# A change to a kernel

A Trainium2 kernel in Tile. Each change is traced through the code before it is run; then its result is given, and at the end why.

## The inputs

From the reference program:

~~~python
D_MODEL = 1024
BATCH = 1
SEQ = 4096
DEPTH = 1
DEC_BATCH = 8
DEC_SEQ = 8
PAST_LEN = 4096
PAGE_SIZE = 128
HEAD_DIM = 64
ATTN_HEADS = D_MODEL // 128
KV_HEADS = max(1, ATTN_HEADS // 4)
Q_PER_KV = ATTN_HEADS // KV_HEADS
ATTN_DIM = ATTN_HEADS * HEAD_DIM
KV_DIM = KV_HEADS * HEAD_DIM
WINDOW = 128
ATTN_BLOCK = WINDOW
MEM_HEADS = 4
MEM_DIM = MEM_HEADS * HEAD_DIM
N_MEM = 256
CONV_DIM = D_MODEL - ATTN_DIM - MEM_DIM
CONV_W = 3
CONV_BUF = CONV_W - 1
MIX_DIM = CONV_DIM + ATTN_DIM + MEM_DIM
IN_DIM = 4 * CONV_DIM + 2 * ATTN_DIM + 2 * KV_DIM + 2 * MEM_DIM
RMS_EPS = 1e-6
kernel_name = "hymba_conv_swa_sink_memxattn_step"
_drawn_inputs = setup_inputs
def setup_inputs(seed: int = 0) -> dict:
    key = jax.random.key(seed)
    ks = jax.random.split(key, 20)
    f32 = jnp.float32
    nrm = lambda k, shp, sc: jax.random.normal(k, shp, f32) * sc
    return {
        "x_prompt": nrm(ks[0], (BATCH, SEQ, D_MODEL), 1.0),
        "x_sample": nrm(ks[1], (DEC_BATCH, DEC_SEQ, D_MODEL), 1.0),
        "mem_prompt": nrm(ks[2], (BATCH, N_MEM, D_MODEL), 1.0),
        "cache_win_k": nrm(ks[3], (DEPTH, DEC_BATCH, WINDOW, KV_HEADS, HEAD_DIM), 1.0),
        "cache_win_v": nrm(ks[4], (DEPTH, DEC_BATCH, WINDOW, KV_HEADS, HEAD_DIM), 1.0),
        "state_conv": nrm(ks[5], (DEPTH, DEC_BATCH, CONV_BUF, CONV_DIM), 1.0),
        "cache_mem_k": nrm(ks[6], (DEPTH, DEC_BATCH, N_MEM, MEM_HEADS, HEAD_DIM), 1.0),
        "cache_mem_v": nrm(ks[7], (DEPTH, DEC_BATCH, N_MEM, MEM_HEADS, HEAD_DIM), 1.0),
        "norm_pre": 1.0 + nrm(ks[8], (DEPTH, D_MODEL), 0.05),
        "norm_post": 1.0 + nrm(ks[9], (DEPTH, D_MODEL), 0.05),
        "norm_mem": 1.0 + nrm(ks[10], (DEPTH, D_MODEL), 0.05),
        "w_in": nrm(ks[11], (DEPTH, D_MODEL, IN_DIM), D_MODEL ** -0.5),
        "conv_w": nrm(ks[12], (DEPTH, CONV_W, CONV_DIM), CONV_W ** -0.5),
        "attn_sinks": nrm(ks[13], (DEPTH, ATTN_HEADS), 0.5),
        "w_mem_kv": nrm(ks[14], (DEPTH, D_MODEL, 2 * MEM_DIM), D_MODEL ** -0.5),
        "w_out": nrm(ks[15], (DEPTH, MIX_DIM, D_MODEL), MIX_DIM ** -0.5),
    }
def setup_inputs(seed=0):
    import zlib
    import numpy as np
    out = dict(_drawn_inputs(seed))
    spreads = {}
    factors = {'attn_sinks': 8.0}
    for name, (base, spread) in spreads.items():
        noise = np.random.default_rng([zlib.crc32(name.encode()), seed]).standard_normal(out[name].shape)
        drawn = base * np.exp(spread * noise) if base else spread * noise
        out[name] = jnp.asarray(drawn.astype(out[name].dtype))
    for name, factor in factors.items():
        out[name] = (out[name] * factor).astype(out[name].dtype)
    return out
~~~

## The kernel

This version passes the check below. Parts that the changes do not touch are left out, as marked.

~~~python
from contextlib import ExitStack
import concourse.bass as bass
import concourse.tile as tile
from concourse import mybir
from concourse.masks import make_identity
from concourse._compat import with_exitstack
F32 = mybir.dt.float32
F32R = mybir.dt.float32r
U8 = mybir.dt.uint8
AF = mybir.ActivationFunctionType
ALU = mybir.AluOpType
AX = mybir.AxisListType
P = 128
D = 1024
KT = D // P
HD = 64
NS = 64
NB = 8
N0 = 256
NC = 384
NCH = 11
EPS = 1e-6
SCALE = 0.125
NEG = -3.0e38
def chunk_tokens(c):
    return N0 if c == 0 else NC
def chunk_start(c):
    return 0 if c == 0 else N0 + (c - 1) * NC
def f(ap):
    return ap.bitcast(F32)
@with_exitstack
def hybrid_layer(ctx: ExitStack, tc: tile.TileContext, a: dict):
    nc = tc.nc
    TE, V, S, G, DMA = nc.tensor, nc.vector, nc.scalar, nc.gpsimd, nc.sync
    const = ctx.enter_context(tc.tile_pool(name="const", bufs=1))
    wpool = ctx.enter_context(tc.tile_pool(name="wpool", bufs=12))
    rawpool = ctx.enter_context(tc.tile_pool(name="rawpool", bufs=2))
    tiny = ctx.enter_context(tc.tile_pool(name="tiny", bufs=4))
    ps = ctx.enter_context(tc.tile_pool(name="ps", bufs=1, space=bass.MemoryType.PSUM))
    proj = ctx.enter_context(ExitStack())
    hpool = proj.enter_context(tc.tile_pool(name="hpool", bufs=20, side="right"))
    xpool = proj.enter_context(tc.tile_pool(name="xpool", bufs=2, side="right"))
    def psum(tag, name):
        return ps.tile([P, 512], F32, tag=tag, name=name, bufs={"z": 3, "s": 2, "t": 2}.get(tag, 1))
    ident = const.tile([P, P], F32, name="ident")
    make_identity(nc, ident)
    ones = const.tile([P, 1], F32, name="ones")
    V.memset(ones, 1.0)
    mhalf = const.tile([P, 4], F32, name="mhalf")
    G.memset(mhalf, -0.5)
    gpre = const.tile([P, KT], F32, name="gpre")
    gmem = const.tile([P, KT], F32, name="gmem")
    convw = const.tile([P, 2, 3], F32, name="convw")
    sink = const.tile([P, 8], F32, name="sink")
    nsink = const.tile([P, 8], F32, name="nsink")
    wmask = const.tile([P, 2, P], U8, name="wmask")
    zs = const.tile([P, 14, NS], F32, name="zs")
    mix_s = const.tile([P, 8, NS], F32, name="mix_s")
    rowd = [tc.dram_tile([chunk_tokens(c) + (NS if c == 0 else 0)], F32, name=f"rowd{c}") for c in range(NCH)]
    mixd = [tc.dram_tile([P, 8, chunk_tokens(c)], F32, name=f"mixd{c}") for c in range(NCH)]
    def split(hi, lo, src, hi_engine=S):
        if hi_engine is S:
            S.copy(hi, src)
        else:
            hi_engine.tensor_copy(hi, src)
        V.tensor_tensor(lo, src, f(hi), op=ALU.subtract)
    def load_weight(src, name, rawpool=rawpool):
        w = wpool.tile([P, 2, 1024], F32R, tag="w", name=name)
        for i in range(2):
            cs = slice(512 * i, 512 * i + 512)
            raw = rawpool.tile([P, 512], F32, tag="raw", name=f"{name}r{i}")
            DMA.dma_start(raw, src[:, cs])
            split(w[:, 0, cs], w[:, 1, cs], raw)
        return w
    def prep_load(c, ph):
        ns = NS if c == 0 else 0
        n = ns + chunk_tokens(c)
        xh = []
        for half in range(2):
            t = xpool.tile([P, 4, NC], F32, tag="x", name=f"x{ph}_{c}_{half}")
            src = a["xt0"] if c == 0 else a["xt"][c - 1]
            DMA.dma_start(t[:, :, :n], src[:, 4 * half : 4 * half + 4, :])
            xh.append(t)
        return [xh[k // 4][:, k % 4, :n] for k in range(KT)]
    def col_blocks(c):
        if c == 0:
            return [(32, 0, NS), (0, NS, P), (1, NS + P, P)]
        return [(2 + 3 * (c - 1) + i, i * P, P) for i in range(3)]
    class Prep:
        def __init__(self, c, ph, sqpool=None):
            self.c, self.ph, self.sqpool = c, ph, sqpool
            self.n = (NS if c == 0 else 0) + chunk_tokens(c)
            self.h = []
        def load(self):
            self.x = prep_load(self.c, self.ph)
        def squares(self, ks):
            c, n, x, sqpool = self.c, self.n, self.x, self.sqpool
            for k in ks:
                if k == 0:
                    self.acc = sqpool.tile([P, NC], F32, tag="acc", name=f"acc{c}", bufs=1)
                    S.activation(self.acc[:, :n], x[k], AF.Square)
                else:
                    sq = sqpool.tile([P, NC], F32, tag="sq", name=f"sq{c}_{k}")
                    S.activation(sq[:, :n], x[k], AF.Square)
                    add = V if c == 0 else G
                    add.tensor_tensor(self.acc[:, :n], self.acc[:, :n], sq[:, :n], op=ALU.add)
        def stats(self):
            c = self.c
            ss = psum("z", f"ss{c}")
            blocks = [(off, P) for off in range(0, self.n, P)]
            for i, (off, w) in enumerate(blocks):
                TE.matmul(ss[:w, i : i + 1], self.acc[:, off : off + w], ones, start=True, stop=True)
            self.rms(None, blocks, ss)
        def rms(self, ss, blocks, whole=None):
            c = self.c
            ms = tiny.tile([P, 4], F32, tag="ms", name=f"ms{c}")
            r = tiny.tile([P, 4], F32, tag="r", name=f"r{c}", bufs=2)
            nb = self.n // P
            if whole is not None:
                V.tensor_scalar(ms[:, :nb], whole[:, :nb], 1.0 / D, EPS, op0=ALU.mult, op1=ALU.add)
            else:
                for i, (off, w) in enumerate(blocks):
                    V.tensor_scalar(ms[:w, i : i + 1], ss[i][:w, 0:1], 1.0 / D, EPS, op0=ALU.mult, op1=ALU.add)
            G.tensor_tensor(r[:, :nb], ms[:, :nb], mhalf[:, :nb], op=ALU.pow)
            if len(blocks) > nb:
                G.tensor_tensor(r[:NS, nb : nb + 1], ms[:NS, nb : nb + 1], mhalf[:NS, 0:1], op=ALU.pow)
            DMA.dma_start(rowd[c][self.n % P : self.n].rearrange("(b p) -> p b", p=P), r[:, : self.n // P],
                          allow_slow_non_contiguous=True)
            if c == 0:
                DMA.dma_start(rowd[c][0:NS].rearrange("(p b) -> p b", b=1), r[:NS, self.n // P : self.n // P + 1],
                              allow_slow_non_contiguous=True)
            self.r, self.blocks = r, blocks
        def spread(self):
            if self.c == 0 and self.sqpool is not None:
                self.rb = psum("s", f"rb{self.ph}_{self.c}")
                for i, (off, w) in enumerate(self.blocks):
                    TE.matmul(self.rb[:, off : off + w], self.r[:w, i : i + 1].to_broadcast([w, P]), ident[:w, :w], start=True, stop=True)
            else:
                self.rb = xpool.tile([P, NC], F32, tag="rb", name=f"rb{self.ph}_{self.c}", bufs=1)
                DMA.dma_start(self.rb[:, : self.n], rowd[self.c].partition_broadcast(P))
        def scale(self, ks):
            for k in ks:
                V.scalar_tensor_tensor(self.x[k], self.x[k], gpre[:, k : k + 1], self.rb[:, : self.n], op0=ALU.mult, op1=ALU.mult)
        def split(self, ks):
            n = self.n
            for k in ks:
                hi = hpool.tile([P, NC], F32R, tag="h", name=f"hi{self.ph}_{self.c}_{k}")
                lo = hpool.tile([P, NC], F32R, tag="h", name=f"lo{self.ph}_{self.c}_{k}")
                split(hi[:, :n], lo[:, :n], self.x[k])
                self.h.append((hi[:, :n], lo[:, :n]))
        def rest(self, sqpool):
            n = self.n
            blocks = [(off, P) for off in range(NS, n, P)] + [(0, NS)]
            ss = [psum("z", f"ss0_{i}") for i in range(len(blocks))]
            for k in range(KT):
                sq = sqpool.tile([P, NC], F32, tag="sq", name=f"sq0_{k}", bufs=4)
                if k % 2 == 0:
                    S.activation(sq[:, :n], self.x[k], AF.Square)
                else:
                    V.tensor_tensor(sq[:, :n], self.x[k], self.x[k], op=ALU.mult)
                for i, (off, w) in enumerate(blocks):
                    TE.matmul(ss[i][:w, 0:1], sq[:, off : off + w], ones, start=k == 0, stop=k == KT - 1)
            self.rms(ss, blocks)
            self.spread()
            for k in range(KT):
                self.scale([k])
                self.split([k])
    class Pipe:
        def __init__(self):
            self.waiting, self.new, self.first, self.second, self.third = [], [], [], [], []
        def add(self, unit):
            self.waiting.append(unit)
        def start(self):
            self.third, self.second = self.second, self.first
            for u in self.second:
                next(u)
            self.first, self.new = self.new, []
            if self.waiting:
                self.new = [self.waiting.pop(0)]
                next(self.new[0])
        def advance(self):
            for u in self.third:
                next(u, None)
            self.third = []
        def drain(self):
            while self.waiting or self.new or self.first or self.second or self.third:
                self.start()
                self.advance()
    def project(h, w, n, name, mid=None):
        z = psum("z", name)
        i = 0
        for k in range(KT):
            if k == KT // 2 and mid is not None:
                mid()
            whi = w[:, 0, k * P : (k + 1) * P]
            wlo = w[:, 1, k * P : (k + 1) * P]
            for l, r in ((whi, h[k][0]), (whi, h[k][1]), (wlo, h[k][0])):
                TE.matmul(z[:, :n], l, r, start=i == 0, stop=i == 3 * KT - 1)
                i += 1
        return z
    def silu_gate(dst, z, n):
        S.activation(dst, z[:, :n], AF.Tanh, scale=0.5)
        V.scalar_tensor_tensor(dst, dst, 1.0, z[:, :n], op0=ALU.add, op1=ALU.mult)
    def stack_q(q0, q1, z, n):
        S.copy(q0[0:64, :n], z[0:64, :n])
        S.copy(q1[64:128, :n], z[64:128, :n])
        V.tensor_tensor(q0[64:128, :n], z[0:64, :n], f(q0[0:64, :n]), op=ALU.subtract)
        V.tensor_tensor(q1[0:64, :n], z[64:128, :n], f(q1[64:128, :n]), op=ALU.subtract)
    with ExitStack() as px:
        cp = px.enter_context(tc.tile_pool(name="conv", bufs=2))
        sqp = px.enter_context(tc.tile_pool(name="sq", bufs=2))
        prep = Prep(0, "x", sqp)
        prep.load()
        with tc.tile_pool(name="first", bufs=12) as first:
            wx = [load_weight(a["w_in"][0], "wx0", first)]
            DMA.dma_start(gpre, a["gpre"])
            with tc.high_priority():
                prep.rest(first)
            wx += [load_weight(a["w_in"][i], f"wx{i}", first) for i in range(1, 12)]
            DMA.dma_start(convw, a["convw"])
            DMA.dma_start(gmem, a["gmem"])
            DMA.dma_start(sink, a["sinks"].partition_broadcast(P))
            V.tensor_scalar(nsink, sink, -1.0, None, op0=ALU.mult)
            wmf = first.tile([P, 2, P], F32, tag="raw", name="wmf")
            DMA.dma_start(wmf, a["wmask"])
            G.tensor_copy(wmask, wmf)
        kv = px.enter_context(tc.tile_pool(name="memkv", bufs=1))
        qp = px.enter_context(tc.tile_pool(name="xq", bufs=4))
        gp = px.enter_context(tc.tile_pool(name="xg", bufs=2))
        pp = px.enter_context(tc.tile_pool(name="xp", bufs=2))
        mk = kv.tile([P, 2, 4, 256], F32R, name="mk")
        mv = kv.tile([P, 2, 2, 4, HD], F32R, name="mv")
        def mem_kv():
            acc = [psum("s", f"mem_acc{m}") for m in range(2)]
            sacc = sqp.tile([P, NC], F32, tag="acc", name="msacc", bufs=1)
            for k in range(KT):
                xm = pp.tile([P, 256], F32, tag="p", name=f"xm{k}")
                DMA.dma_start(xm, a["memt"][:, k, :])
                wm = pp.tile([P, 512], F32, tag="pt", name=f"wm{k}", bufs=3)
                DMA.dma_start(wm, a["wmem"][:, k, :])
                if k == 0:
                    S.activation(sacc[:, :256], xm, AF.Square)
                else:
                    sq = sqp.tile([P, NC], F32, tag="sq", name=f"msq{k}")
                    S.activation(sq[:, :256], xm, AF.Square)
                    G.tensor_tensor(sacc[:, :256], sacc[:, :256], sq[:, :256], op=ALU.add)
                V.tensor_scalar(xm, xm, gmem[:, k : k + 1], None, op0=ALU.mult)
                for m in range(2):
                    TE.matmul(acc[m], xm[:, m * P : (m + 1) * P], wm, start=k == 0, stop=k == KT - 1)
            ss = psum("pv", "mem_ss")
            for m in range(2):
                TE.matmul(ss[:, m : m + 1], sacc[:, m * P : (m + 1) * P], ones, start=True, stop=True)
            for m in range(2):
                ms = tiny.tile([P, 4], F32, tag="ms", name=f"mms{m}")
                V.tensor_scalar(ms[:, 0:1], ss[:, m : m + 1], 1.0 / D, EPS, op0=ALU.mult, op1=ALU.add)
                rm = tiny.tile([P, 4], F32, tag="ms", name=f"mrm{m}")
                G.tensor_tensor(rm[:, 0:1], ms[:, 0:1], mhalf[:, 0:1], op=ALU.pow)
                o = pp.tile([P, 512], F32, tag="p", name=f"mkv{m}")
                V.tensor_scalar(o, acc[m], rm[:, 0:1], None, op0=ALU.mult)
                DMA.dma_start(a["o_memk"][m * P : (m + 1) * P, :], o[:, 0:256])
                DMA.dma_start(a["o_memv"][m * P : (m + 1) * P, :], o[:, 256:512])
                for j in range(2):
                    src = o[:, 256 + 128 * j : 384 + 128 * j].rearrange("p (h d) -> p h d", h=2)
                    split(mv[:, m, j, 0:4:3, :], mv[:, m, j, 1:3, :], src)
                t = psum("t", f"mkt{m}")
                for j in range(2):
                    TE.transpose(t[:, j * P : (j + 1) * P], o[:, j * P : (j + 1) * P], ident)
                for h in range(4):
                    j, r = h // 2, (h % 2) * 64
                    src = t[r : r + 64, j * P : (j + 1) * P]
                    for half in range(2):
                        S.copy(mk[half * 64 : half * 64 + 64, 0, h, m * P : (m + 1) * P], src)
                    for half in range(2):
                        V.tensor_tensor(mk[half * 64 : half * 64 + 64, 1, h, m * P : (m + 1) * P], src,
                                        f(mk[r : r + 64, 0, h, m * P : (m + 1) * P]), op=ALU.subtract)
        def xattn_unit(c, h, q, g, off0, nb):
            w = nb * P
            j, hh = h // 2, h % 2
            p = pp.tile([P, 3, 256], F32, tag="p", name=f"xp{c}_{h}")
            mx = tiny.tile([P, 4], F32, tag="mx", name=f"xmx{c}_{h}")
            nm = tiny.tile([P, 4], F32, tag="nm", name=f"xnm{c}_{h}")
            den = tiny.tile([P, 4], F32, tag="den", name=f"xden{c}_{h}")
            rd = tiny.tile([P, 4], F32, tag="rd", name=f"xrd{c}_{h}")
            for i0 in range(0, nb, 2):
                m = min(2, nb - i0)
                cs = slice(i0, i0 + m)
                s = psum("s", f"xs{c}_{h}_{i0}").rearrange("p (b k) -> p b k", b=2)
                for i in range(m):
                    o0 = off0 + (i0 + i) * P
                    for part in range(2):
                        TE.matmul(s[:, i, :], q[:, o0 : o0 + P], mk[:, part, h, :], start=part == 0, stop=part == 1)
                V.tensor_reduce(mx[:, cs], s[:, :m, :], axis=AX.X, op=ALU.max)
                V.tensor_scalar(nm[:, cs], mx[:, cs], -SCALE, None, op0=ALU.mult)
                for i in range(m):
                    S.activation(p[:, i0 + i, :], s[:, i, :], AF.Exp, bias=nm[:, i0 + i : i0 + i + 1], scale=SCALE,
                                 accum_out=den[:, i0 + i : i0 + i + 1])
            V.reciprocal(rd[:, :nb], den[:, :nb])
            for i in range(nb):
# ... lines 299 to 301 left out
            for kt in range(2):
                t = psum("t", f"xt{c}_{h}_{kt}")
                for i in range(nb):
                    TE.transpose(t[:, i * P : (i + 1) * P], p[:, i, kt * P : (kt + 1) * P], ident)
                pt = pp.tile([P, 2, NC], F32R, tag="pt", name=f"xpt{c}_{h}_{kt}", bufs=3)
                split(pt[:, 0, :w], pt[:, 1, :w], t[:, :w])
                pts.append(pt)
            yield 1
            o = psum("pv", f"xo{c}_{h}")
            for i, (kt, part) in enumerate(((0, 0), (0, 1), (1, 0), (1, 1))):
                TE.matmul(o[:, :w], mv[:, kt, j, 2 * hh : 2 * hh + 2, :].rearrange("p a d -> p (a d)"), pts[kt][:, part, :w],
                          start=i == 0, stop=i == 3)
            join(g[hh * 64 : hh * 64 + 64, j, off0 : off0 + w], o[:, :w], hh, f"{c}_{h}")
        def join(g, o, half, name):
            r, other = slice(half * 64, half * 64 + 64), slice(64 - half * 64, 128 - half * 64)
            tmp = cp.tile([P, NC], F32, tag="tmp", name=f"xtmp{name}", bufs=1)
            t = tmp[r, : o.shape[-1]]
            S.copy(t, o[other])
            V.tensor_tensor(t, o[r], t, op=ALU.add)
            G.tensor_tensor(g, g, t, op=ALU.mult)
        ub_prev = [None, None]
        def conv_stage(c, ct, h, n, ns):
            np_ = n - ns
            z_c = project(h, wx[4 * ct], n, f"zcc{c}_{ct}", pipe.start)
            ub = cp.tile([P, 2 + NC], F32, tag="ub", name=f"ub{c}_{ct}")
            S.copy(ub[:, 2 : 2 + np_], z_c[:, ns:n])
            if ns:
                us = cp.tile([P, NB, 10], F32, tag="us", name=f"us{ct}")
                S.copy(us[:, :, 2:10], z_c[:, :ns].rearrange("p (b t) -> p b t", b=NB))
                DMA.dma_start(us[:, :, 0:2], a["convst"][ct])
                V.memset(ub[:, 0:2], 0.0)
            else:
                V.tensor_copy(ub[:, 0:2], ub_prev[ct])
            yield
            z_h = project(h, wx[1 + 4 * ct], n, f"zch{c}_{ct}", pipe.start)
            V.tensor_tensor(ub[:, 2 : 2 + np_], z_h[:, ns:n], ub[:, 2 : 2 + np_], op=ALU.mult)
            acc = cp.tile([P, NC], F32, tag="cacc", name=f"cacc{c}_{ct}")
            parts = [(ub, acc[:, ns:n], np_, None)]
            if ns:
                V.tensor_tensor(us[:, :, 2:10], z_h[:, :ns].rearrange("p (b t) -> p b t", b=NB), us[:, :, 2:10], op=ALU.mult)
                parts.append((us, acc[:, :ns].rearrange("p (b t) -> p b t", b=NB), 8, 1))
                DMA.dma_start(a["o_convs"][ct], us[:, :, 8:10])
            ub_prev[ct] = tiny.tile([P, 2], F32, tag=f"tail{ct}", name=f"tail{c}_{ct}", bufs=2)
# ... lines 345 to 347 left out
            for u, dst, m, batched in parts:
                for i in range(3):
                    src = u[:, :, i : i + m] if batched else u[:, i : i + m]
                    if i == 0:
                        V.tensor_scalar(dst, src, convw[:, ct, 0:1], None, op0=ALU.mult)
                    else:
                        V.scalar_tensor_tensor(dst, src, convw[:, ct, i : i + 1], dst, op0=ALU.mult, op1=ALU.add)
            yield
            th = cp.tile([P, NC], F32, tag="th", name=f"cth{c}_{ct}")
# ... lines 357 to 359 left out
            V.scalar_tensor_tensor(th[:, :n], z_b[:, :n], 0.5, th[:, :n], op0=ALU.mult, op1=ALU.mult)
            G.tensor_tensor(acc[:, :n], acc[:, :n], th[:, :n], op=ALU.mult)
            DMA.dma_start(mixd[c][:, ct, :], acc[:, ns:n])
            if ns:
                V.tensor_copy(mix_s[:, ct, :], acc[:, :ns])
            yield
        pipe = Pipe()
        wait = []
        def gates(c, h, n, ns):
            g = gp.tile([P, 2, NC], F32, tag="g", name=f"xg{c}")
            for j in range(2):
                silu_gate(g[:, j, :n], project(h, wx[8 + j], n, f"zmg{c}_{j}", pipe.start), n)
                if j == 1 and ns:
                    V.tensor_copy(zs[:, 12:14, :], g[:, :, :ns])
                yield g
        def queries(c, h, n, ns, g):
            for j in range(2):
                z = project(h, wx[10 + j], n, f"zmq{c}_{j}", pipe.start)
                qs = []
                for i in range(2):
                    qs.append(qp.tile([P, NC], F32R, tag="q", name=f"xq{c}_{j}{i}"))
                stack_q(qs[0], qs[1], z, n)
                if ns:
                    S.copy(zs[:, 10 + j, :], z[:, :ns])
                for i in range(2):
                    pipe.add(xattn_unit(c, 2 * j + i, qs[i], g, ns, (n - ns) // P))
                yield
        def xc_slots(c, h, n, ns):
            def attn():
                for g in gates(c, h, n, ns):
                    yield
                for _ in queries(c, h, n, ns, g):
                    yield
                outs.append((c, g, ns, n))
            conv = [conv_stage(c, ct, h, n, ns) for ct in range(2)]
            order = {0: [conv[0], conv[1], attn()], 1: [conv[0], attn(), conv[1]]}.get(c, [attn(), conv[0], conv[1]])
            for stage in order:
                yield from stage
        outs = []
        for c in range(NCH):
            ns = NS if c == 0 else 0
            n = ns + chunk_tokens(c)
            nxt = Prep(c + 1, "x", sqp) if c + 1 < NCH else Prep(0, "w")
            for slot, _ in enumerate(xc_slots(c, prep.h, n, ns)):
                pipe.advance()
                if slot == 1:
                    nxt.load()
                if nxt.sqpool is not None:
                    if 2 <= slot <= 5:
                        nxt.squares([2 * (slot - 2), 2 * (slot - 2) + 1])
                    if slot == 6:
                        nxt.stats()
                if slot == 7:
                    nxt.spread()
                    if c == 0:
                        mem_kv()
                if slot in (8, 9):
                    nxt.scale(range(4 * (slot - 8), 4 * (slot - 8) + 4))
                if slot == 10:
                    nxt.split(range(KT))
            prep = nxt
            if c > 0:
                pipe.drain()
                for c_, g_, ns_, n_ in outs:
                    DMA.dma_start(mixd[c_][:, 2:4, :], g_[:, :, ns_:n_])
                outs.clear()
    ww = [load_weight(a["w_in"][12 + i], f"ww{i}") for i in range(10)]
    pw = ctx.enter_context(ExitStack())
    if True:
        kp = pw.enter_context(tc.tile_pool(name="wk", bufs=1))
        qp = pw.enter_context(tc.tile_pool(name="wq", bufs=8))
        gp = pw.enter_context(tc.tile_pool(name="wg", bufs=2))
        vp_ = pw.enter_context(tc.tile_pool(name="wv", bufs=7))
        pp = pw.enter_context(tc.tile_pool(name="wp", bufs=2))
        negs = kp.tile([P, 2, P], F32, name="negs")
# ... lines 435 to 437 left out
        def window_unit(b, off, boff, kvh, qs, kst, g, vt, vt_prev):
            first = b == 0
            sm = pp.tile([P, 4, P], F32, tag="sm", name=f"sm{b}_{kvh}")
            for half in range(2):
                s = psum("s", f"ws{b}_{kvh}_{half}")
                s3 = s.rearrange("p (h k) -> p h k", h=2)
                for hh in range(2):
                    for part in range(2):
                        TE.matmul(s3[:, hh, :], qs[2 * (2 * half + hh) + kvh][:, off : off + P],
                                  kst[:, 2 * kvh + part, boff : boff + 2 * P], start=part == 0, stop=part == 1)
                S.copy(sm[:, 2 * half : 2 * half + 2, :], s3[:, :, P : 2 * P])
                V.copy_predicated(sm[:, 2 * half : 2 * half + 2, :], wmask, negs if first else s3[:, :, 0:P])
            mx = tiny.tile([P, 4], F32, tag="mx", name=f"wmx{b}_{kvh}")
            V.tensor_reduce(mx, sm, axis=AX.X, op=ALU.max)
            nm = tiny.tile([P, 4], F32, tag="nm", name=f"wnm{b}_{kvh}")
            V.scalar_tensor_tensor(nm, mx, -SCALE, nsink[:, 4 * kvh : 4 * kvh + 4], op0=ALU.mult, op1=ALU.min)
            es = tiny.tile([P, 4], F32, tag="es", name=f"wes{b}_{kvh}")
            V.tensor_tensor(es, nm, sink[:, 4 * kvh : 4 * kvh + 4], op=ALU.add)
            S.activation(es, es, AF.Exp)
            den = tiny.tile([P, 4], F32, tag="den", name=f"wden{b}_{kvh}")
            for hh in range(4):
                S.activation(sm[:, hh, :], sm[:, hh, :], AF.Exp, bias=nm[:, hh : hh + 1], scale=SCALE,
                             accum_out=den[:, hh : hh + 1])
            V.tensor_tensor(den, den, es, op=ALU.add)
            rd = tiny.tile([P, 4], F32, tag="rd", name=f"wrd{b}_{kvh}")
# ... lines 463 to 465 left out
            yield 1
            t = psum("t", f"wt{b}_{kvh}")
            for hh in range(4):
                TE.transpose(t[:, hh * P : (hh + 1) * P], sm[:, hh, :], ident)
            pt = pp.tile([P, 2, 4, P], F32R, tag="pt", name=f"wpt{b}_{kvh}")
            t3 = t.rearrange("p (h q) -> p h q", h=4)
            split(pt[:, 0], pt[:, 1], t3)
            steps = []
            if not first:
                pv = pp.tile([P, 2, 4, P], F32R, tag="pv", name=f"wpv{b}_{kvh}")
# ... lines 476 to 483 left out
            yield 1
            o = psum("pv", f"wo{b}_{kvh}")
            for i, (l, r) in enumerate(steps):
                TE.matmul(o, l[:, 2 * kvh : 2 * kvh + 2, :].rearrange("p a d -> p (a d)"), r.rearrange("p h q -> p (h q)"),
                          start=i == 0, stop=i == len(steps) - 1)
            r, other = slice(kvh * 64, kvh * 64 + 64), slice(64 - kvh * 64, 128 - kvh * 64)
            tmp = pp.tile([P, 512], F32, tag="tmp", name=f"wtmp{b}_{kvh}")
            S.copy(tmp[r], o[other])
            V.tensor_tensor(tmp[r], o[r], tmp[r], op=ALU.add)
            G.tensor_tensor(g[r, :, off : off + P], g[r, :, off : off + P], tmp[r].rearrange("p (h q) -> p h q", h=4), op=ALU.mult)
        pipe = Pipe()
        done = None
        for c in range(NCH):
# ... lines 497 to 501 left out
            kst = wpool.tile([P, 2, 1024], F32R, tag="w", name=f"kst{c}").rearrange("p a (b k) -> p (a b) k", b=2)
# ... lines 503 to 509 left out
            for kvh in range(2):
                src = z[kvh * 64 : kvh * 64 + 64, ns:n]
                m = n - ns
                for half in range(2):
                    S.copy(kst[half * 64 : half * 64 + 64, 2 * kvh, P : P + m], src)
                for half in range(2):
                    V.tensor_tensor(kst[half * 64 : half * 64 + 64, 2 * kvh + 1, P : P + m], src,
                                    f(kst[kvh * 64 : kvh * 64 + 64, 2 * kvh, P : P + m]), op=ALU.subtract)
            if ns:
                S.copy(zs[:, 4, :], z[:, :ns])
            if last:
                kl = pp.tile([P, P], F32, tag="tmp", name="kl")
# ... lines 522 to 525 left out
            vT = pp.tile([P, NC], F32, tag="tmp", name=f"vT{c}")
# ... lines 527 to 533 left out
            g = gp.tile([P, 4, NC], F32, tag="g", name=f"wg{c}")
            for j in range(4):
# ... lines 536 to 538 left out
                if j == 0:
                    for b, off, w in col_blocks(c):
                        if w == P:
                            t = psum("t", f"vtp{b}")
                            TE.transpose(t[:, 0:P], vT[:, off : off + P], ident)
                            vt = vp_.tile([P, 4, HD], F32R, tag="v", name=f"vt{b}")
                            split(vt[:, 0:4:3, :], vt[:, 1:3, :], t[:, 0:P].rearrange("p (h d) -> p h d", h=2))
                            vts.append(vt)
                if j == 1 and nxt is not None:
                    nxt.load()
                    nxt.spread()
            if ns:
                V.tensor_copy(zs[:, 6:10, :], g[:, :, :ns])
            qs = []
            for j in range(4):
                if j == 3 and nxt is not None:
                    nxt.split(range(KT))
                z = project(h, ww[6 + j], n, f"zq{c}_{j}", pipe.start if j < 3 else None)
                q0 = qp.tile([P, NC], F32R, tag="q", name=f"wq{c}_{j}0")
                q1 = qp.tile([P, NC], F32R, tag="q", name=f"wq{c}_{j}1")
                stack_q(q0, q1, z, n)
                qs += [q0, q1]
                if ns:
                    S.copy(zs[:, j, :], z[:, :ns])
                if nxt is not None and j < 3:
                    nxt.scale([(0, 1, 2), (3, 4, 5), (6, 7)][j])
                if j < 3:
# ... lines 566 to 568 left out
                    if done is not None:
                        done()
            i = 0
            for b, off, w in col_blocks(c):
                if w == P:
                    for kvh in range(2):
                        pipe.add(window_unit(b, off, off - ns, kvh, qs, kst, g, vts[i], v_prev[0]))
                    v_prev[0] = vts[i]
                    i += 1
            def done(c=c, g=g, ns=ns, n=n):
                DMA.dma_start(mixd[c][:, 4:8, :], g[:, :, ns:n])
            prep = nxt
    proj.close()
    wo = [load_weight(a["w_out"][k], f"wo{k}") for k in range(KT)]
    if True:
        yp = ctx.enter_context(tc.tile_pool(name="yp", bufs=2, side="right"))
        yc = ctx.enter_context(tc.tile_pool(name="yc", bufs=1, side="right"))
        gpost = yc.tile([P, D], F32, name="gpost")
        DMA.dma_start(gpost, a["gpost"].partition_broadcast(P))
        def y_block(b, i, pipe=None):
            if b == 32:
                m, raw = NS, mix_s
                xsrc, dst = a["x_s"], a["o_ys"]
            else:
                m = P
                c = 0 if b < 2 else 1 + (b - 2) // 3
                off = b * P - chunk_start(c)
                raw = yp.tile([P, 8, P], F32, tag="mix", name=f"mix{b}")
                DMA.dma_start(raw, mixd[c][:, :, off : off + P])
                xsrc, dst = a["x_p"][b * P : (b + 1) * P, :], a["o_yp"][b * P : (b + 1) * P, :]
            xr = yp.tile([P, D], F32, tag="xr", name=f"xr{b}")
            DMA.dma_start(xr[:m], xsrc)
            hi = yp.tile([P, 8, P], F32R, tag="mhi", name=f"mhi{b}")
            lo = yp.tile([P, 8, P], F32R, tag="mlo", name=f"mlo{b}")
            split(hi[:, :, :m], lo[:, :, :m], raw)
            st = tiny.tile([P, 4], F32, tag="ms", name=f"yst{b}")
            y = []
            yn = yp.tile([P, D], F32, tag="yn", name=f"yn{b}")
            for half in range(2):
                acc = psum("z" if i < 6 or i % 2 == 0 else "s", f"y{b}_{half}")
                cs = slice(half * 512, half * 512 + 512)
                j = 0
                for k in range(KT):
                    if k == KT // 2 and pipe is not None:
                        pipe.start()
                    for l, r in ((hi, 0), (lo, 0), (hi, 1)):
                        TE.matmul(acc[:m], l[:, k, :m], wo[k][:, r, cs], start=j == 0, stop=j == 3 * KT - 1)
                        j += 1
                S.activation(yn[:m, cs], acc[:m], AF.Square, accum_out=st[:m, half : half + 1])
                y.append(acc)
                if pipe is not None:
                    pipe.advance()
            V.tensor_tensor(st[:m, 2:3], st[:m, 0:1], st[:m, 1:2], op=ALU.add)
            V.tensor_scalar(st[:m, 2:3], st[:m, 2:3], 1.0 / D, EPS, op0=ALU.mult, op1=ALU.add)
            G.tensor_tensor(st[:m, 3:4], st[:m, 2:3], mhalf[:m, 0:1], op=ALU.pow)
            for half in range(2):
                cs = slice(half * 512, half * 512 + 512)
                V.scalar_tensor_tensor(yn[:m, cs], y[half][:m], st[:m, 3:4], gpost[:m, cs], op0=ALU.mult, op1=ALU.mult)
                add = V if i == 32 else G
                add.tensor_tensor(yn[:m, cs], yn[:m, cs], xr[:m, cs], op=ALU.add)
                if i == 32:
                    DMA.dma_start(dst[:, cs], yn[:m, cs])
            if i < 32:
                DMA.dma_start(dst, yn[:m])
        def transpose_to(dst, srcs, name):
            t = psum("t", name)
            off = 0
            for s_, r in srcs:
                TE.transpose(t[:r, off : off + P], s_, ident)
                off += P
            S.copy(dst, t[: srcs[0][1], :off])
        def sample_mem(sp):
            km = sp.tile([P, 2, NB, 256], F32, name="skm")
            vm = sp.tile([P, 2, NB, 256], F32, name="svm")
# ... lines 643 to 645 left out
            qb = sp.tile([P, 2, NB, 32], F32, name="sqm")
            G.memset(qb, 0.0)
            for j in range(2):
                for hh in range(2):
                    r = slice(hh * 64, hh * 64 + 64)
                    V.tensor_copy(qb[r, j, :, (2 * j + hh) * 8 : (2 * j + hh) * 8 + 8],
                                  zs[r, 10 + j, :].rearrange("p (b t) -> p b t", b=NB))
            s = psum("s", "sms")
            s3 = s.rearrange("p (h k) -> p h k", h=2)
            for b in range(NB):
                rows = slice(32 * (b % 4), 32 * (b % 4) + 32)
                for j in range(2):
                    TE.matmul(s3[rows, b // 4, :], qb[:, j, b, :], km[:, j, b, :], start=j == 0, stop=j == 1,
                              tile_position=(0, 32 * (b % 4)))
            mx = tiny.tile([P, 4], F32, tag="mx", name="smmx")
            V.tensor_reduce(mx[:, 0:2], s3, axis=AX.X, op=ALU.max)
            nm = tiny.tile([P, 4], F32, tag="nm", name="smnm")
            V.tensor_scalar(nm[:, 0:2], mx[:, 0:2], -SCALE, None, op0=ALU.mult)
            den = tiny.tile([P, 4], F32, tag="den", name="smden")
            p = sp.tile([P, 2, 256], F32, name="smp")
            for i in range(2):
                S.activation(p[:, i, :], s3[:, i, :], AF.Exp, bias=nm[:, i : i + 1], scale=SCALE, accum_out=den[:, i : i + 1])
            rd = tiny.tile([P, 4], F32, tag="rd", name="smrd")
            V.reciprocal(rd[:, 0:2], den[:, 0:2])
            for i in range(2):
                V.tensor_scalar(p[:, i, :], p[:, i, :], rd[:, i : i + 1], None, op0=ALU.mult)
            pt = sp.tile([P, 2, 2, P], F32, name="smpt")
            transpose_to(pt.rearrange("p a b c -> p (a b c)"),
                         [(p[:, bh, kt * P : (kt + 1) * P], P) for kt in range(2) for bh in range(2)], "smt")
            o = psum("pv", "smo")
            o3 = o.rearrange("p (bh c) -> p bh c", bh=2)
            for b in range(NB):
                c0 = 32 * (b % 4)
                for kt in range(2):
                    TE.matmul(o3[c0 : c0 + 32, b // 4, :], pt[:, kt, b // 4, c0 : c0 + 32], vm[:, kt, b, :],
                              start=kt == 0, stop=kt == 1, tile_position=(0, c0))
            on = sp.tile([P, 2, 256], F32, name="smon")
# ... lines 683 to 694 left out
        def sample_window(sp):
            kc = sp.tile([P, NB, P], F32, name="skc")
            vc = sp.tile([P, NB, P], F32, name="svc")
            DMA.dma_start(kc, a["cwk"])
            DMA.dma_start(vc, a["cwv"])
            msk = sp.tile([P, 4, 192], U8, name="smask")
            neg = sp.tile([P, 4, 192], F32, name="sneg")
            DMA.dma_start(neg, a["smask"])
            G.tensor_copy(msk, neg)
            scol = sp.tile([P, 2], F32, name="scol")
# ... lines 705 to 707 left out
            qb = sp.tile([P, NB, 64], F32, name="sqw")
# ... lines 709 to 714 left out
            vn = sp.tile([64, P], F32, name="svn")
            transpose_to(vn, [(zs[:, 5, :], 64)], "svnt")
            sm = sp.tile([P, 4, 192], F32, name="ssm")
# ... lines 718 to 729 left out
            mx = tiny.tile([P, 4], F32, tag="mx", name="swmx")
            V.tensor_reduce(mx, sm, axis=AX.X, op=ALU.max)
            nm = tiny.tile([P, 4], F32, tag="nm", name="swnm")
            V.tensor_scalar(nm, mx, -SCALE, scol[:, 1:2], op0=ALU.mult, op1=ALU.min)
            es = tiny.tile([P, 4], F32, tag="es", name="swes")
            S.activation(es, nm, AF.Exp, bias=scol[:, 0:1])
            den = tiny.tile([P, 4], F32, tag="den", name="swden")
# ... lines 737 to 739 left out
            rd = tiny.tile([P, 4], F32, tag="rd", name="swrd")
# ... lines 741 to 743 left out
            pt = sp.tile([P, 4, P], F32, name="swpt")
            transpose_to(pt.rearrange("p a b -> p (a b)"), [(sm[:, i, 0:P], P) for i in range(4)], "swt0")
            ptn = sp.tile([64, 4, P], F32, name="swptn")
# ... lines 747 to 762 left out
        for i in range(33):
# ... lines 764 to 767 left out
            if i == 8:
                with tc.tile_pool(name="smem", bufs=1) as pool:
                    sample_mem(pool)
            if i == 12:
                with tc.tile_pool(name="swin", bufs=1) as pool:
                    sample_window(pool)
            y_block(i if i < 24 else (32 if i == 24 else i - 1), i, pipe if i < 5 else None)
_OUTS = {
# ... lines 776 to 779 left out
def _layout(np, i):
    x_p = i["x_prompt"][0]
    x_s = i["x_sample"].reshape(64, 1024)
    def tr(x):
        return x.T.reshape(8, 128, -1).transpose(1, 0, 2)
# ... lines 785 to 811 left out
    o["sinkcol"] = np.tile(np.repeat(i["attn_sinks"][0], 8), 2).reshape(128, 1)
# ... lines 813 to 831 left out
def kernel(**inputs):
# ... lines 833 to 840 left out
    for name, arr in lay.items():
        arrays[f"in_{name}"] = arr
        args[name] = nc.dram_tensor(f"in_{name}", arr.shape, _mybir.dt.from_np(arr.dtype), kind="ExternalInput").ap()
    for name, shape in _OUTS.items():
        args[name] = nc.dram_tensor(name, shape, _mybir.dt.float32, kind="ExternalOutput").ap()
# ... lines 846 to 850 left out
    def new_rows(i):
        return kn[:, i].reshape(2, 64, 8, 8).transpose(2, 3, 0, 1)
# ... lines 853 to 867 left out
~~~

## The check

Each version is built for the chip and then run in the instruction-level simulator with its race detector on. The run must end, and the outputs must be finite and agree with the reference within bounds. A version can fail by a data race, a semaphore race, a deadlock, NaN or inf, wrong values, a read of memory that it has not written, or a refusal by the build. The simulator fills memory that was never written with NaN and refuses most reads of bytes that still belong to an earlier tile. Tile gives a tile its slot at its first write; tiles of one tag take their slots in the order in which the code first writes them, while other ready work may be reordered; a deadlock over slots is found when the kernel is built.

## Change 1, to the kernel above

~~~diff
--- before.py
+++ after.py
@@ -38,8 +38,8 @@
     tiny = ctx.enter_context(tc.tile_pool(name="tiny", bufs=4))
     ps = ctx.enter_context(tc.tile_pool(name="ps", bufs=1, space=bass.MemoryType.PSUM))
     proj = ctx.enter_context(ExitStack())
+    xpool = proj.enter_context(tc.tile_pool(name="xpool", bufs=2, side="right"))
     hpool = proj.enter_context(tc.tile_pool(name="hpool", bufs=20, side="right"))
-    xpool = proj.enter_context(tc.tile_pool(name="xpool", bufs=2, side="right"))
     def psum(tag, name):
         return ps.tile([P, 512], F32, tag=tag, name=name, bufs={"z": 3, "s": 2, "t": 2}.get(tag, 1))
     ident = const.tile([P, P], F32, name="ident")
@@ -148,23 +148,22 @@
                 lo = hpool.tile([P, NC], F32R, tag="h", name=f"lo{self.ph}_{self.c}_{k}")
                 split(hi[:, :n], lo[:, :n], self.x[k])
                 self.h.append((hi[:, :n], lo[:, :n]))
-        def rest(self, sqpool):
-            n = self.n
-            blocks = [(off, P) for off in range(NS, n, P)] + [(0, NS)]
-            ss = [psum("z", f"ss0_{i}") for i in range(len(blocks))]
-            for k in range(KT):
-                sq = sqpool.tile([P, NC], F32, tag="sq", name=f"sq0_{k}", bufs=4)
-                if k % 2 == 0:
-                    S.activation(sq[:, :n], self.x[k], AF.Square)
-                else:
-                    V.tensor_tensor(sq[:, :n], self.x[k], self.x[k], op=ALU.mult)
-                for i, (off, w) in enumerate(blocks):
-                    TE.matmul(ss[i][:w, 0:1], sq[:, off : off + w], ones, start=k == 0, stop=k == KT - 1)
-            self.rms(ss, blocks)
+        def rest(self):
+            blocks = [(off, P) for off in range(NS, self.n, P)] + [(0, NS)]
+            ss = tiny.tile([P, 4], F32, tag="ss0", name="ss0", bufs=1)
+            for i, (off, w) in enumerate(blocks):
+                S.activation(self.nat[i][:w], self.nat[i][:w], AF.Square, accum_out=ss[:w, i : i + 1])
+            self.rms([ss[:, i : i + 1] for i in range(len(blocks))], blocks)
             self.spread()
             for k in range(KT):
                 self.scale([k])
                 self.split([k])
+        def load_rows(self, pool):
+            self.nat = []
+            for i, src in enumerate((a["x_p"][0:P, :], a["x_p"][P : 2 * P, :], a["x_s"])):
+                t = pool.tile([P, D], F32, tag="nat", name=f"nat{i}", bufs=3)
+                DMA.dma_start(t[: src.shape[0]], src)
+                self.nat.append(t)
     class Pipe:
         def __init__(self):
             self.waiting, self.new, self.first, self.second, self.third = [], [], [], [], []
@@ -210,12 +209,13 @@
         cp = px.enter_context(tc.tile_pool(name="conv", bufs=2))
         sqp = px.enter_context(tc.tile_pool(name="sq", bufs=2))
         prep = Prep(0, "x", sqp)
-        prep.load()
         with tc.tile_pool(name="first", bufs=12) as first:
+            prep.load_rows(first)
+            prep.load()
+            DMA.dma_start(gpre, a["gpre"])
             wx = [load_weight(a["w_in"][0], "wx0", first)]
-            DMA.dma_start(gpre, a["gpre"])
             with tc.high_priority():
-                prep.rest(first)
+                prep.rest()
             wx += [load_weight(a["w_in"][i], f"wx{i}", first) for i in range(1, 12)]
             DMA.dma_start(convw, a["convw"])
             DMA.dma_start(gmem, a["gmem"])
@@ -404,6 +404,8 @@
                 pipe.advance()
                 if slot == 1:
                     nxt.load()
+                if slot == 4 and c == 0:
+                    mem_kv()
                 if nxt.sqpool is not None:
                     if 2 <= slot <= 5:
                         nxt.squares([2 * (slot - 2), 2 * (slot - 2) + 1])
@@ -411,8 +413,6 @@
                         nxt.stats()
                 if slot == 7:
                     nxt.spread()
-                    if c == 0:
-                        mem_kv()
                 if slot in (8, 9):
                     nxt.scale(range(4 * (slot - 8), 4 * (slot - 8) + 4))
                 if slot == 10:
@@ -581,11 +581,12 @@
     proj.close()
     wo = [load_weight(a["w_out"][k], f"wo{k}") for k in range(KT)]
     if True:
-        yp = ctx.enter_context(tc.tile_pool(name="yp", bufs=2, side="right"))
+        yps = [ctx.enter_context(tc.tile_pool(name=f"yp{i}", bufs=1, side="right")) for i in range(2)]
         yc = ctx.enter_context(tc.tile_pool(name="yc", bufs=1, side="right"))
         gpost = yc.tile([P, D], F32, name="gpost")
         DMA.dma_start(gpost, a["gpost"].partition_broadcast(P))
         def y_block(b, i, pipe=None):
+            yp = yps[i % 2]
             if b == 32:
                 m, raw = NS, mix_s
                 xsrc, dst = a["x_s"], a["o_ys"]
@@ -596,11 +597,11 @@
                 raw = yp.tile([P, 8, P], F32, tag="mix", name=f"mix{b}")
                 DMA.dma_start(raw, mixd[c][:, :, off : off + P])
                 xsrc, dst = a["x_p"][b * P : (b + 1) * P, :], a["o_yp"][b * P : (b + 1) * P, :]
-            xr = yp.tile([P, D], F32, tag="xr", name=f"xr{b}")
-            DMA.dma_start(xr[:m], xsrc)
             hi = yp.tile([P, 8, P], F32R, tag="mhi", name=f"mhi{b}")
             lo = yp.tile([P, 8, P], F32R, tag="mlo", name=f"mlo{b}")
             split(hi[:, :, :m], lo[:, :, :m], raw)
+            xr = yp.tile([P, D], F32, tag="xr", name=f"xr{b}")
+            DMA.dma_start(xr[:m], xsrc)
             st = tiny.tile([P, 4], F32, tag="ms", name=f"yst{b}")
             y = []
             yn = yp.tile([P, D], F32, tag="yn", name=f"yn{b}")
~~~

### Trace

1. The diff, hunk by hunk.
 - `xpool` is opened before `hpool`. Both are on the right side, with the same `bufs` and the same tags.
 - `Prep.rest` loses the `sq` tiles (four of `[P, NC]`), the three `psum("z", "ss0_*")` banks and the matmuls on `ones`. In their place come Square activations over `self.nat[i]` with `accum_out` into a new tiny tile `ss0`. `load_rows` is new, with tag `nat`, bufs 3, `[P, 1024]`.
 - The prologue calls `load_rows(first)` and then `load()`. The `gpre` DMA moves ahead of weight 0, and `rest()` takes no pool.
 - `mem_kv()` moves from slot 7 of chunk 0, after `nxt.spread()`, to slot 4 of chunk 0, before that slot's `nxt.squares`. Tags touched: `s`, `pv`, `t`, `acc`, `sq`, `p`, `pt`, `ms`.
 - `yp` with two buffers becomes `yps[0]` and `yps[1]` with one buffer each, chosen by `i % 2`.
 - In `y_block`, the `xr` tile and its DMA move below the hi/lo split.

2. Pool order and space. The swap changes addresses, not totals. In `first`, raw takes 12 × 2048 = 24576 bytes and `nat` takes 3 × 4096 = 12288, so 36864 bytes; before it was 24576 + 4 × 1536 = 30720. That pool closes before `memkv`, `xq`, `xg` and `xp` open above the same base. These take 8192 + 4096 (mk, mv), 6144 (xq), 6144 (xg), and 6144 + 9216 (xp), so 39936 bytes. The old peak already exceeded 36864, so the larger `first` fits in what the passing version used. The two yps pools together hold what one pool with bufs 2 held. `ss0` is 16 bytes per partition.

3. New `rest`. Does the order of `nat` match `blocks`? `blocks` is (64, 128), (192, 128), (0, 64), because n = 320. `load_rows` takes `x_p[0:128]`, `x_p[128:256]`, `x_s`. The old code put the sample columns first (0..63) and the prompt after them, so index 0 is prompt rows 0..127, index 1 is rows 128..255 and index 2 is the sample. They match, if `_layout` (partly left out) keeps that order in `xt0`, which `ns` used throughout confirms. The activation is in place over `self.nat[i][:w]`: 128, 128 and 64 partitions, all written by the DMA. `accum_out=ss[:w, i : i + 1]` writes columns 0, 1 and, on 64 rows, 2.

 `rms` reads `ss[i][:w, 0:1]`, which is column i of the tile on exactly the rows written. The pow runs on `r[:, :2]` with nb = 320 // 128 = 2, then on `r[:NS, 2:3]`. Every operand is in SBUF, so GpSimd may take it. Sums run over all 1024 features, and `1.0 / D` divides correctly. Nothing unwritten is read here.

4. Does `gpre` still arrive before its reader? `scale` reads `gpre` inside `rest`, after the DMA in code order, so Tile orders it. `spread` for chunk 0 reads `self.r` and `ident`, both written earlier.

5. `y_block`. Each tag of `yp` had two buffers, and now parity picks the pool: i = 0 takes yps[0], i = 1 yps[1], i = 2 yps[0] again. At i = 24 `b == 32` and no `mix` tile is taken from yps[0], which only leaves that slot idle. `xr` is written before the add that reads it. No fault.

6. The moved `mem_kv`. Who holds the slots that it takes at slot 4? In chunk 0 `nxt` is `Prep(1, "x", sqp)`, so `nxt.sqpool` is `sqp`. The squares run by hand:
 - slot 2: `squares([0, 1])`. k = 0 makes `self.acc = sqpool.tile(... tag="acc", name="acc1", bufs=1)` and writes it; k = 1 writes `sq1_1` and adds to acc1.
 - slot 3: k = 2, 3 use `sq1_2`, `sq1_3`.
 - slot 4: `mem_kv()` now, then k = 4, 5.
 - slot 5: k = 6, 7.
 - slot 6: `stats()`, whose matmul reads `self.acc[:, off : off + w]`; this is the last access to acc1.
 `mem_kv` makes `sacc = sqp.tile([P, NC], F32, tag="acc", name="msacc", bufs=1)`: same pool, same tag, one slot. A tile's release depends on all of its accessors, so msacc's first write, `S.activation(sacc[:, :256], xm, AF.Square)`, waits until the slot-6 matmuls on acc1 are done. In the old code slot 7 came after slot 6, and that wait pointed backwards.

7. Can reordering save it? The scheduler may run later ready work while msacc waits, so the question is whether the squares of slots 4 and 5 can pass `mem_kv`. They need tiles of tag `sq`, whose pool has bufs 2: `sqpool.tile([P, NC], F32, tag="sq", name=f"sq{c}_{k}")`. `mem_kv` takes the same tag from the same pool: `sq = sqp.tile([P, NC], F32, tag="sq", name=f"msq{k}")` for k = 1..7. The order of first writes in the code is sq1_1, sq1_2, sq1_3, msq1, ..., msq7, sq1_4, ..., sq1_7, and tiles of one tag are first written in that order.
 - msq1 and msq2 get the two slots once sq1_2 and sq1_3 are added into acc1; their Square needs only `xm`.
 - Their reader is `G.tensor_tensor(sacc[:, :256], sacc[:, :256], sq[:, :256], op=ALU.add)`. It needs msacc's first write, which lacks a slot, so neither msq1 nor msq2 is released.
 - msq3 finds both slots held. sq1_4 stands behind msq3..msq7 in the tag.
 - acc1's add for k = 4 needs sq1_4. The stats matmul needs the adds for k = 4..7.
 The cycle is: msacc → release of acc1 → stats → add k = 4 → sq1_4 → msq3 → release of msq1 → add into msacc → msacc. It lies entirely on printed lines, and no priority order breaks it.

8. Could the left-out lines of `conv_stage` shift the slot numbers? Only the loop body's order matters: slot 4 precedes slot 6 for any generator that yields at least seven times, and slots 0..7 are plainly reached since the slot-7 work is needed. Left-out lines inside `conv_stage` cannot remove a use of tags `acc` and `sq` that is printed here.

9. Other tags in the moved call. `s` has two banks, both taken by `mem_acc0` and `mem_acc1`. `rb` for chunk 0 is released after `prep.rest`, and no xattn unit has been queued by slot 4, so `s` adds no second cycle. `gmem` is written in the prologue. `mk` and `mv` are still written before the first `xattn_unit`.

10. Weighing. Steps 2 to 5 leave no fault. The cycle of step 7 is certain on every schedule and would be found over slots while the kernel is built, before any value, race or NaN could show. Forecast: a deadlock between the `acc` tag (one slot) and the `sq` tag (two slots), caused by `mem_kv()` standing before the remaining squares and the stats of chunk 1.

Verdict before the run: it deadlocks (chance of passing: 3 in 100).

### Result

The version deadlocked.

~~~text
DeadlockException: Deadlock detected!
Tile msacc_497 (needed by I-502, InstActivation from kernel.py::242) is waiting for a slot of tag 'acc' of pool 'sq' (bufs=1); all of that tag's slots are held by acc1_424.
Tile xm2_516 (needed by I-517, InstDMACopy from kernel.py::238) is waiting for a slot of tag 'p' of pool 'xp' (bufs=2); all of that tag's slots are held by xm0_498, xm1_506.
Tile wm3_528 (needed by I-529, InstDMACopy from kernel.py::240) is waiting for a slot of tag 'pt' of pool 'xp' (bufs=3); all of that tag's slots are held by wm0_500, wm1_508, wm2_518.
Tile xx_2_0_1041 (needed by I-1042, InstDMACopy from kernel.py::82) is waiting for a slot of tag 'x' of pool 'xpool' (bufs=2); all of that tag's slots are held by xx_1_0_392, xx_1_1_394.
Tile ww1r0_7217 (needed by I-7218, InstDMACopy from kernel.py::72) is waiting for a slot of tag 'raw' of pool 'rawpool' (bufs=2); all of that tag's slots are held by ww0r0_7208, ww0r1_7212.
Tile ww0_7207 (needed by I-7210, InstTensorCopy from kernel.py::63) is waiting for a slot of tag 'w' of pool 'wpool' (bufs=12); all of that tag's slots are held by wx0_137, wx10_284, wx11_293, wx1_203, wx2_212, wx3_221, wx4_230, wx5_239, wx6_248, wx7_257, wx8_266, wx9_275.
If the tiles on a line above must be live at the same time, raise bufs= for their tag or give some of them another tag.
  line 847, in kernel: with _tile.TileContext(nc) as tc:
~~~

## Trying a fix

Steps 6 and 7 found this cycle: msacc_497 waits for the single `acc` slot of pool `sq` held by acc1_424. The repair must let `msacc` start before chunk 1's stats; its own tag does so and keeps `mem_kv()` at slot 4.

~~~diff
--- before.py
+++ after.py
@@ -233,5 +233,5 @@
         def mem_kv():
             acc = [psum("s", f"mem_acc{m}") for m in range(2)]
-            sacc = sqp.tile([P, NC], F32, tag="acc", name="msacc", bufs=1)
+            sacc = sqp.tile([P, 256], F32, tag="macc", name="msacc", bufs=1)
             for k in range(KT):
                 xm = pp.tile([P, 256], F32, tag="p", name=f"xm{k}")
~~~

With its own slot, msacc can be written at once; each msq is released by its add, so sq1_4 to sq1_7 get slots and stats can finish. The waits on `p` and `pt` only followed. The risk is space: 1024 more bytes in the convolution phase, about 211.6 KB by the printed tiles, below the window phase's 212.9 KB. That later peak, with `ss0` in it, is close to the limit and remains the main doubt. Chance of passing: 85 in 100.

The patched version passed the check.

The pass confirms that the patch cures the fault; the patched version was not run on a chip. It keeps the early call and gives up 1024 bytes. "The waits on `p` and `pt` only followed" is false of `p`: that wait is a link of the cycle. "Must" is too strong: a separate tag for the `msq` tiles would likely also free chunk 1's stats. No run tested the other hunks alone. The window phase's 212.9 KB cannot be recounted: with each tile rounded up to 32 bytes, the printed tiles give about 211.9 KB, or 212.4 KB once `yps` and `yc` replace `hpool` and `xpool`, so any more would have to lie in left-out lines.

## Why change 1 failed

The way from msacc back to acc1 runs through tag `p`, not through two full `sq` slots; no line of the message names the tag `sq`. With no slot for xm2, the Square into msq2 has no input. sq1_4 stands behind msq2 by the order rule under "The check", so acc1 never gets its k = 4 add.

In the kernel before, `mem_kv()` stood in slot 7, after `stats()`, so every access to acc1 preceded msacc in the code.

The lines for xx_2_0, the `wm3` load and the weights are likely consequences.

On a chip. The build stops while the instructions are being ordered, so no program exists and nothing reaches a chip.

The trace in hindsight. Step 6 and the order rule used in step 7 decided it. Step 7 is false where it says "msq1 and msq2 get the two slots" and "msq3 finds both slots held", and in the links of its cycle that rest on them, "sq1_4 → msq3 → release of msq1". The Square into msq2 already lacks its input, so sq1_4 stands behind msq2, and the second `sq` slot need not be full. Step 10's "between the `acc` tag (one slot) and the `sq` tag (two slots)" omits `p` for the same reason. Step 9 looked only at `s`, not at `p` or `pt`. The byte sums of step 2 recount correctly. The patched version leaves the edits of steps 2 to 5 untouched and passes with them. Step 8 needed no guess: the printed yields alone give ten slots.

To carry over. When a call that allocates from a shared tag is moved earlier between another tile's first write and its last read, check every tag the call uses: a tag whose slots are all held deadlocks if the remaining accesses of each holder need slots that tiles of the call hold, or stand ahead of in their tag, until one of the first tag's slots is free.
